# One hybrid layer step combining sparse attention, state-space recurrence and output projection

A Trainium2 kernel in Tile, and a series of changes to it. Each change is traced through the code, then its result is given.

The kernel runs one hybrid layer step for 512 prompt rows and 8 sample rows: projections, normalised and rotated attention, a state-space branch and an output projection. Work is written as Python generators such as `dense`, `ssm_all` and `sample`, which the helper `merge` interleaves, while many matmuls use high and low F32R halves through `mm3`. Tiles come from tagged pools with fixed slot counts, and PSUM banks are routed to tags by `ROUTE`. For the state-space part, small per-group constants live in slices that `part_of` cuts from two `ssm` tiles, and `ssm_tables` builds a phase table `E` of 64 block steps that `ssm_run` multiplies around a scan. Data dependences between engines are ordered by the waits that the framework derives from each tile's accesses, with `issue_after` adding chosen issue-order edges and `add_manual_dep`, called here with `AFTER`, adding chosen Sync dependences.

## The inputs

The reference program's inputs, by name, type and shape:

~~~text
x_prompt: float32 [1, 512, 1024]
x_sample: float32 [8, 1, 1024]
cache_kv: float32 [1, 80, 128, 4, 2, 64]
cache_win: float32 [1, 8, 512, 2, 2, 64]
state_ssm_re: float32 [1, 8, 32, 64]
state_ssm_im: float32 [1, 8, 32, 64]
page_table: int32 [8, 8]
norm_w: float32 [1, 1024]
w_in: float32 [1, 1024, 2840]
gate_b: float32 [1, 8, 3]
q_norm_w: float32 [1, 64]
k_norm_w: float32 [1, 3, 64]
cmp_pe: float32 [1, 2, 32, 64]
cmp_w1: float32 [1, 2, 2048, 128]
cmp_b1: float32 [1, 2, 128]
cmp_w2: float32 [1, 2, 128, 64]
ssm_lam_re: float32 [1, 32, 64]
ssm_lam_im: float32 [1, 32, 64]
ssm_log_step: float32 [1, 32]
ssm_b_re: float32 [1, 32, 64, 16]
ssm_b_im: float32 [1, 32, 64, 16]
ssm_c_re: float32 [1, 32, 16, 64]
ssm_c_im: float32 [1, 32, 16, 64]
ssm_d: float32 [1, 512]
w_glu: float32 [1, 512, 1024]
w_out: float32 [1, 1024, 1024]
~~~

## The kernel

This version passes the check below. Parts that the changes do not touch are left out, as marked.

~~~python
import math
from contextlib import ExitStack
import concourse.bass as bass
import concourse.tile as tile
from concourse import mybir
from concourse._compat import with_exitstack
F32 = mybir.dt.float32
F32R = mybir.dt.float32r
BF16 = mybir.dt.bfloat16
I32 = mybir.dt.int32
AF = mybir.ActivationFunctionType
ALU = mybir.AluOpType
AX = mybir.AxisListType
AFTER = mybir.DependencyInfo(mybir.DependencyClass.Sync, mybir.DependencyReason.DATA)
PSUM = bass.MemoryType.PSUM
DRAM = bass.MemoryType.DRAM
NEG = -1e30
EPS = 1e-6
NH, NP, NLD, NWH, NK, NK3, NS = 16, 5, 4, 8, 8, 2, 4
NWARM = 9
HW = 1040
KW = 576
C_ID, C_GRP, C_CAUS, C_CMASK, C_ROPE = 0, 128, 192, 320, 448
C_OK, C_OHB, C_ROPS, C_BLK, C_BASE, C_OHH, C_OHBT, C_DM, C_SEL = 512, 513, 545, 561, 577, 578, 586, 842, 858
NC_CST = 874
def dap(ap, off, dims):
    return bass.AP(tensor=ap.tensor, offset=ap.offset + off, ap=[list(d) for d in dims])
@with_exitstack
# ... lines 29 to 36 left out
):
    nc = tc.nc
    G, T = nc.gpsimd, nc.tensor
    class PsumFirst:
        def __init__(self, eng):
            self.eng = eng
        def __getattr__(self, name):
            f = getattr(self.eng, name)
            def call(*args, **kw):
                if any(getattr(a, "space", None) == PSUM for a in [*args[1:], *kw.values()]):
                    with tc.high_priority():
                        return f(*args, **kw)
                return f(*args, **kw)
            return call
    V, S = PsumFirst(nc.vector), PsumFirst(nc.scalar)
    big = ctx.enter_context(tc.tile_pool(name="big", bufs=1))
    sm = ctx.enter_context(tc.tile_pool(name="sm", bufs=1))
    dram = ctx.enter_context(tc.tile_pool(name="dram", bufs=1, space=DRAM))
    psum = ctx.enter_context(tc.tile_pool(name="psum", bufs=1, space=PSUM))
    cnt = [0]
    last = {}
    def nm(p):
        cnt[0] += 1
        return f"{p}{cnt[0]}"
    def ht(name, cols=1024, dt=F32, parts=128):
        return big.tile([parts, cols], dt, tag="H", name=nm(name), bufs=NH)
    def pt_(name, cols=1024, dt=F32, parts=128):
        return big.tile([parts, cols], dt, tag="P", name=nm(name), bufs=NP)
    def ld(name, cols=1024, dt=F32, parts=128):
        return big.tile([parts, cols], dt, tag="ld", name=nm(name), bufs=NLD)
    def wh(name, cols=1024):
        return big.tile([128, cols], F32R, tag="wh", name=nm(name), bufs=NWH)
    def st(shape, name, dt=F32, bufs=1, tag=None):
        n = nm(name)
        return sm.tile(shape, dt, tag=tag or n, name=n, bufs=bufs)
    def k2(name, cols=512, parts=128, dt=F32):
        return sm.tile([parts, cols], dt, tag="k2", name=nm(name), bufs=NK)
    def k3(name, cols=512, parts=128, dt=F32):
        return sm.tile([parts, cols], dt, tag="k3", name=nm(name), bufs=NK3)
    def k1(name, cols=128, parts=128, dt=F32):
        return sm.tile([parts, cols], dt, tag="k1", name=nm(name), bufs=NS)
    ROUTE = dict(a="a", tr="t", ac="c", ph="ph", qk="a", S="a", po="a", glu="a", wo="a", pc="a", pcv="a", pcT="t", pT="t", p2="c",
                 mixed="c", cmp="c", gpk="t", gx="t", gs="c", win="c", fin="c")
    BANKS = dict(a=3, t=2, c=2, ph=1)
    def pb(use):
        tag = ROUTE[use]
        return psum.tile([128, 512], F32, tag=tag, name=nm(tag), bufs=BANKS[tag])
    def split(hi, lo, src):
        S.copy(hi, src)
        V.tensor_tensor(lo, src, hi.bitcast(F32), op=ALU.subtract)
    def mm3(out, ah, al, bh, bl, start, stop):
        T.matmul(out, ah, bh, start=start, stop=False, skip_group_check=True)
        T.matmul(out, al, bh, start=False, stop=False, skip_group_check=True)
        T.matmul(out, ah, bl, start=False, stop=stop, skip_group_check=True)
    def run(*gens):
        for g in gens:
            for _ in g:
                pass
    def merge(*streams):
        done = [0] * len(streams)
        live = set(range(len(streams)))
        while live:
            i = min(live, key=lambda j: (done[j] + 0.5) / streams[j][1])
            done[i] += 1
            if next(streams[i][0], 0) == 0:
                live.discard(i)
    def chain(*gens):
        for g in gens:
            yield from g
# ... lines 106 to 124 left out
    def rstd_of(out, ssq, n, parts, cols):
        V.tensor_scalar(out, ssq, 1.0 / n, EPS, op0=ALU.mult, op1=ALU.add)
        return G.tensor_tensor(out, out, mhalf[:parts, :cols], op=ALU.pow)
# ... lines 128 to 135 left out
    def hh(k):
        return hTh[k // 2][:, 520 * (k % 2):520 * (k % 2) + 520]
    def hl(k):
        return hTl[k // 2][:, 520 * (k % 2):520 * (k % 2) + 520]
# ... lines 140 to 144 left out
    def rms_rows(rs, xtile, parts, on_v):
        ss = st([parts, 1], "ss", bufs=4, tag="ss")
        if on_v:
            V.scalar_tensor_tensor(xsq[1][:parts], xtile, 1.0, xtile, op0=ALU.mult, op1=ALU.mult, accum_out=ss)
        else:
            S.activation(xsq[0][:parts], xtile, AF.Square, accum_out=ss)
        last["pow"] = rstd_of(rs, ss, 1024, parts, 1)
# ... lines 152 to 167 left out
    def prep(c0, n=256, cols=None, use=None):
        return list(prep_steps(c0, n, cols, use))[-1]
# ... lines 170 to 208 left out
    for i in range(4):
        with tc.issue_after(last["l" if i % 2 else "h"].ins):
            rms_rows(rsd[:, i:i + 1], xts[i], 128, i % 2 == 1)
    p = pb("tr")
# ... lines 213 to 217 left out
    def chan_mm(W, evac_b, evac_a, first=False):
        A = pb("a")
# ... lines 220 to 226 left out
        for c2 in range(2):
            csl = slice(128 * c2, 128 * c2 + 128)
            B = pb("a")
# ... lines 230 to 238 left out
    scr_u = dram.tile([512, 528], F32, name="scr_u")
    scr_y = dram.tile([512, 520], F32, name="scr_y")
    scr_k = dram.tile([4, 240, 128], F32, name="scr_k")
    zt = k2("zt", 512, 112)
    with tc.issue_after(last["pow"].ins):
        G.memset(zt, 0.0)
        nc.gpsimd.dma_start(scr_k[:, 128:240, :].rearrange("q p n -> p q n"), zt.rearrange("p (q n) -> p q n", q=4))
    U = []
    def u_mm(wc, W):
        ts = [k3("uT", 528) for _ in range(2)]
        body = lambda t: t[:, 8:520].rearrange("p (s k) -> p k s", k=64)
        def evac_b(c2, B):
            V.tensor_tensor(body(ts[c2])[:, 32:64, :], B[:, 0:256].rearrange("p (k s) -> p k s", s=8),
                            rsT[:, 256:512].rearrange("p (k s) -> p k s", s=8), op=ALU.mult)
            V.tensor_copy(ts[c2][:, 0:8], B[:, 256:264])
            V.tensor_copy(ts[c2][:, 520:528], B[:, 256:264])
        def evac_a(A):
            for c2 in range(2):
                V.tensor_tensor(body(ts[c2])[:, 0:32, :], A[:, c2].rearrange("p (k s) -> p k s", s=8),
                                rsT[:, 0:256].rearrange("p (k s) -> p k s", s=8), op=ALU.mult)
        run(chan_mm(W, evac_b, evac_a, wc == 0))
        for c2 in range(2):
# ... lines 261 to 263 left out
            tv = ut.rearrange("p (g n) -> p g n", n=80)
            with tc.issue_after(last["pow"].ins):
                G.memset(ut, 0.0)
            for s in range(8):
                a, b = (0, 72) if s == 0 else ((8, 80) if s == 7 else (8, 72))
                src = scr_u[128 * ct:128 * ct + 128, 64 * s + a:64 * s + b].rearrange("(g c) n -> c g n", c=16)
                nc.sync.dma_start(tv[16 * s:16 * s + 16, :, a:b], src)
            U.append(tv)
    nc.sync.dma_start(cst[:, 128:NC_CST], cst_d[:, 128:NC_CST])
    nw4 = st([128, 4, 64], "nw4")
    nc.sync.dma_start(nw4[:, 0, :], dap(q_norm_w, 0, [[0, 128], [1, 64]]))
    nc.sync.dma_start(nw4[:, 1:4, :], dap(k_norm_w, 0, [[0, 128], [64, 3], [1, 64]]))
    V.tensor_scalar(nw4[:, 0, :], nw4[:, 0, :], 0.125, None, op0=ALU.mult)
    gb = st([128, 24], "gb")
    nc.sync.dma_start(gb, dap(gate_b, 0, [[0, 128], [1, 24]]))
    identb = st([128, 128], "identb", BF16)
    V.tensor_copy(identb, ident)
    identr = st([128, 128], "identr", F32R)
    V.tensor_copy(identr, ident)
    causb = st([128, 128], "causb", BF16)
    V.tensor_copy(causb, cst[:, C_CAUS:C_CAUS + 128])
    cmaskb = st([128, 4, 32], "cmaskb", BF16)
    V.tensor_copy(cmaskb.rearrange("p a b -> p (a b)"), cst[:, C_CMASK:C_CMASK + 128])
    kvt = [big.tile([128, 768], F32, tag="kv", name=f"kvt{i}", bufs=5) for i in range(4)]
    kvs = big.tile([8, 768], F32, tag="kv", name="kvs", bufs=5)
    qraw = [ht("qraw"), ht("qraw")]
    qsr = st([8, 512], "qsr", tag="Dm")
    gates = st([128, 5, 24], "gates")
    def rowset(i):
        if i < 4:
            return 128, kvt[i], qraw[i // 2][:, 512 * (i % 2):512 * (i % 2) + 512]
        return 8, kvs, qsr
    QKV = ((1024, 256), (1280, 256), (2048, 256), (2304, 256), (2560, 280))
    def put(i, c, src, copy):
        n, kv_, qk_ = rowset(i)
        if c < 2:
            copy(qk_[:, 256 * c:256 * c + 256], src[:, 0:256])
            return
        kd = c - 2
        copy(kv_[:, 256 * kd:256 * kd + 256], src[:, 0:256])
        if c == 4:
            if i < 4:
                V.scalar_tensor_tensor(gates[:, i, :], src[:, 256:280], rsd[:, i:i + 1], gb, op0=ALU.mult, op1=ALU.add)
            else:
                V.tensor_tensor(gates[:n, i, :], src[:, 256:280], gb[:n], op=ALU.add)
    def qkv_prep(c):
        n = QKV[c][1]
        pz = pb("ph")
        def use(raw, k0, nk):
            for k in range(k0, k0 + nk):
                q = k % 4
                T.matmul(pz[32 * q:32 * q + 8, :n], xsT[:, 8 * k:8 * k + 8], raw[:, k - k0], start=(k < 4), stop=(k >= 4),
                         skip_group_check=True, tile_position=(0, 32 * q))
        W = prep(*QKV[c], use=use)
# ... lines 318 to 323 left out
    def qkv_mm(c, W):
        n = QKV[c][1]
        for i in range(4):
            tsl = slice(128 * i, 128 * i + 128)
            if i % 2 == 0 or n > 256:
                acc = pb("a")
            o = 256 * (i % 2) if n == 256 else 0
            for k in range(8):
                mm3(acc[:, o:o + n], hh(k)[:, tsl], hl(k)[:, tsl], W[k][0], W[k][1], k == 0 and o == 0, k == 7)
            put(i, c, acc[:, o:o + n], lambda out, src: S.mul(out, src, rsd[:, i:i + 1]))
    pi = math.pi
    lsb = k2("lsb", 128, 16)
    V.tensor_copy(lsb.rearrange("p (a n) -> p a n", n=64), ls.unsqueeze(2).to_broadcast([16, 2, 64]))
    spT = st([128, 50], "spT")
    p = pb("ac")
# ... lines 339 to 344 left out
    so = [0, 0]
    def part_of(n, w):
        j = 0 if so[0] + n * w <= HW else 1
        o = so[j]
        so[j] += n * w
        return ssm[j][:, o:o + n * w].rearrange("p (a b) -> p a b", b=w)
    tb = part_of(16, 16)
    dt_, mag, ang, cs, sn, ar, ai, den, t1, t2, fr, fi, mag8, ur, ui, nr = [tb[:, j, :] for j in range(16)]
    hpi = st([128, 1], "hpi")
    V.memset(hpi, pi / 2)
    MAGIC = 12582912.0
    pw2 = st([128, 16], "pw2", I32)
    def exp_exact(out, x, n, r):
        V.tensor_scalar(n, x, 88.0, -87.0, op0=ALU.min, op1=ALU.max)
        V.tensor_copy(r, n)
        V.tensor_scalar(n, n, 1.0 / math.log(2.0), MAGIC, op0=ALU.mult, op1=ALU.add)
        V.tensor_scalar(n, n, MAGIC, None, op0=ALU.subtract)
        L1 = 0.693359375
        V.scalar_tensor_tensor(r, n, -L1, r, op0=ALU.mult, op1=ALU.add)
# ... lines 364 to 370 left out
        V.tensor_tensor(out, out, pw2.bitcast(F32), op=ALU.mult)
    exp_exact(dt_, spT[:, 34:50], t1, t2)
    V.tensor_tensor(nr, lr, dt_, op=ALU.mult)
    V.tensor_tensor(ang, li, dt_, op=ALU.mult)
    exp_exact(mag, nr, t1, t2)
    V.tensor_scalar(t2, ang, 1.0 / (2 * pi), MAGIC, op0=ALU.mult, op1=ALU.add)
    V.tensor_scalar(t2, t2, MAGIC, None, op0=ALU.subtract)
    C1, C2 = 6.28125, 0.0019350051879882812
    C3 = 2 * pi - C1 - C2
    V.scalar_tensor_tensor(t1, t2, -C1, ang, op0=ALU.mult, op1=ALU.add)
    V.scalar_tensor_tensor(t1, t2, -C2, t1, op0=ALU.mult, op1=ALU.add)
    V.scalar_tensor_tensor(t1, t2, -C3, t1, op0=ALU.mult, op1=ALU.add)
    PIF = 3.1415925
    V.tensor_scalar(ur, t1, 1536.0, None, op0=ALU.add)
    V.tensor_scalar(ur, ur, 1536.0, None, op0=ALU.subtract)
    V.tensor_tensor(ui, t1, ur, op=ALU.subtract)
    V.tensor_scalar(t1, t1, PIF, -PIF, op0=ALU.min, op1=ALU.max)
    S.activation(sn, t1, AF.Sin)
    V.scalar_tensor_tensor(t2, t1, -1.0, t1, op0=ALU.mult, op1=ALU.max)
    S.activation(cs, t2, AF.Sin, bias=hpi, scale=-1.0)
    kk8 = st([128, 18], "kk8")
    V.tensor_scalar(kk8[:, 0:16], cst[:, C_BLK:C_BLK + 16], 8.0, None, op0=ALU.mult)
    V.memset(kk8[:, 16:17], 128.0)
    V.memset(kk8[:, 17:18], 256.0)
    UW = [part_of(16, 18), st([128, 16, 18], "UW")]
    gk = lambda t: t.rearrange("p (g k) -> p g k", k=18)
    th_, tn = k2("th", 288), k2("tn", 288)
    kb = kk8.unsqueeze(1).to_broadcast([128, 16, 18])
    V.tensor_tensor(gk(th_), ur.unsqueeze(2).to_broadcast([128, 16, 18]), kb, op=ALU.mult)
    V.tensor_scalar(tn, th_, 1.0 / (2 * pi), MAGIC, op0=ALU.mult, op1=ALU.add)
    V.tensor_scalar(tn, tn, MAGIC, None, op0=ALU.subtract)
    V.scalar_tensor_tensor(th_, tn, -C1, th_, op0=ALU.mult, op1=ALU.add)
    V.scalar_tensor_tensor(th_, tn, -C2, th_, op0=ALU.mult, op1=ALU.add)
    V.scalar_tensor_tensor(th_, tn, -C3, th_, op0=ALU.mult, op1=ALU.add)
    V.tensor_tensor(gk(tn), ui.unsqueeze(2).to_broadcast([128, 16, 18]), kb, op=ALU.mult)
    V.tensor_tensor(th_, th_, tn, op=ALU.add)
    V.tensor_scalar(th_, th_, PIF, -PIF, op0=ALU.min, op1=ALU.max)
    S.activation(UW[1].rearrange("p g k -> p (g k)"), th_, AF.Sin)
    V.scalar_tensor_tensor(tn, th_, -1.0, th_, op0=ALU.mult, op1=ALU.max)
    S.activation(UW[0].rearrange("p g k -> p (g k)"), tn, AF.Sin, bias=hpi, scale=-1.0)
    V.tensor_tensor(ar, mag, cs, op=ALU.mult)
    V.tensor_tensor(ai, mag, sn, op=ALU.mult)
    V.tensor_tensor(den, lr, lr, op=ALU.mult)
    V.tensor_tensor(t1, li, li, op=ALU.mult)
    V.tensor_tensor(den, den, t1, op=ALU.add)
    V.reciprocal(den, den)
    V.tensor_scalar(nr, ar, 1.0, None, op0=ALU.subtract)
    V.tensor_tensor(t1, nr, lr, op=ALU.mult)
    V.tensor_tensor(t2, ai, li, op=ALU.mult)
    V.tensor_tensor(t1, t1, t2, op=ALU.add)
    V.tensor_tensor(fr, t1, den, op=ALU.mult)
    V.tensor_tensor(t1, ai, lr, op=ALU.mult)
    V.tensor_tensor(t2, nr, li, op=ALU.mult)
    V.tensor_tensor(t1, t1, t2, op=ALU.subtract)
    V.tensor_tensor(fi, t1, den, op=ALU.mult)
    def cmul(eng, orr, oi, xr, xi, yr, yi, s1, s2):
        eng.tensor_tensor(s1, xr, yr, op=ALU.mult)
        eng.tensor_tensor(s2, xi, yi, op=ALU.mult)
        eng.tensor_tensor(orr, s1, s2, op=ALU.subtract)
        eng.tensor_tensor(s1, xr, yi, op=ALU.mult)
        eng.tensor_tensor(s2, xi, yr, op=ALU.mult)
        eng.tensor_tensor(oi, s1, s2, op=ALU.add)
    pwr, pwi, pni = part_of(9, 16), part_of(9, 16), st([128, 9, 16], "pni", tag="pni")
    scra, scrb = part_of(4, 16), part_of(4, 16)
    V.memset(pwr[:, 8], 1.0)
    V.memset(pwi[:, 8], 0.0)
    V.tensor_copy(pwr[:, 7], ar)
    V.tensor_copy(pwi[:, 7], ai)
    cmul(V, pwr[:, 6], pwi[:, 6], ar, ai, ar, ai, scra[:, 0], scrb[:, 0])
    bc = lambda t, e, n: t[:, e:e + 1].to_broadcast([128, n, 16])
    cmul(V, pwr[:, 4:6], pwi[:, 4:6], pwr[:, 6:8], pwi[:, 6:8], bc(pwr, 6, 2), bc(pwi, 6, 2), scra[:, 0:2], scrb[:, 0:2])
    cmul(V, pwr[:, 0:4], pwi[:, 0:4], pwr[:, 4:8], pwi[:, 4:8], bc(pwr, 4, 4), bc(pwi, 4, 4), scra[:, 0:4], scrb[:, 0:4])
    V.tensor_scalar(pni, pwi, -1.0, None, op0=ALU.mult)
    V.tensor_tensor(mag8, mag, mag, op=ALU.mult)
    V.tensor_tensor(mag8, mag8, mag8, op=ALU.mult)
    V.tensor_tensor(mag8, mag8, mag8, op=ALU.mult)
    CTr, CTi, CNi = part_of(16, 16), part_of(16, 16), st([128, 16, 16], "CNi", tag="CNi")
    for src, ct_ in ((c_re, CTr), (c_im, CTi)):
        cn = k2("cn", 256).rearrange("p (q n) -> p q n", n=64)
        nc.sync.dma_start(cn, src[0].rearrange("(q g) c n -> (g c) q n", q=4))
        p = pb("ac")
        for q in range(4):
            T.transpose(p[:64, 128 * q:128 * q + 128], cn[:, q, :], ident)
        pv = p[:64, :].rearrange("p (a b c) -> p a b c", b=2, c=16)
        for g2 in range(2):
            S.copy(ct_[64 * g2:64 * g2 + 64], pv[:, :, g2, :])
    V.tensor_scalar(CNi, CTi, -1.0, None, op0=ALU.mult)
    br_t, bi_t = k2("br", 256), k2("bi", 256)
    g3 = lambda t: t.rearrange("p (g c) -> p g c", c=16)
    nc.sync.dma_start(g3(br_t), b_re[0].rearrange("(a b) n c -> (b n) a c", b=2))
    nc.sync.dma_start(g3(bi_t), b_im[0].rearrange("(a b) n c -> (b n) a c", b=2))
    bbr, bbi = part_of(16, 16), part_of(16, 16)
    cmul(V, bbr, bbi, g3(br_t), g3(bi_t), fr.unsqueeze(2).to_broadcast([128, 16, 16]),
         fi.unsqueeze(2).to_broadcast([128, 16, 16]), g3(k2("bs", 256)), g3(k2("bs", 256)))
    h0 = st([128, 2, 8, 16], "h0", tag="h0")
    for a, src in enumerate((state_re, state_im)):
# ... lines 467 to 473 left out
    Dm = st([128, 512], "Dm", tag="fT1")
    nc.sync.dma_start(Dm[96:128], dap(ssm_d, 0, [[0, 32], [1, 512]]))
    V.tensor_tensor(Dm[96:128].rearrange("p (g c) -> p g c", c=16), Dm[96:128].rearrange("p (g c) -> p g c", c=16),
                    cst[96:128, C_DM:C_DM + 16].unsqueeze(1).to_broadcast([32, 32, 16]), op=ALU.mult)
    def ssm_tables(sq):
        gs = slice(4 * sq, 4 * sq + 4)
        P_ = pt_("P")
        Pr, Pi, pt1, pt2 = P_[:, 0:512], P_[:, 512:1024], k2("pt"), k2("pt")
        def v4(t):
            return t.rearrange("p (g s c) -> p g s c", s=8, c=16)
        def pw4(t, e0):
            return t[:, e0:e0 + 8, gs].rearrange("p e g -> p g e").unsqueeze(3).to_broadcast([128, 4, 8, 16])
        def c4(t):
            return t[:, gs].unsqueeze(2).to_broadcast([128, 4, 8, 16])
        V.tensor_tensor(v4(pt1), pw4(pwr, 1), c4(bbr), op=ALU.mult)
        G.tensor_tensor(v4(pt2), pw4(pni, 1), c4(bbi), op=ALU.mult)
# ... lines 490 to 495 left out
        for g2 in range(2):
            sl = slice(64 * g2, 64 * g2 + 64)
            S.copy(cb[sl, 0, :, g2, :], CTr[sl, gs])
            S.copy(cb[sl, 1, :, g2, :], CNi[sl, gs])
        WX = pt_("WX")
        for a in range(2):
# ... lines 502 to 518 left out
        V.tensor_tensor(k3_[96:128], k3_[96:128], Dm[96:128, 128 * sq:128 * sq + 128].rearrange("p (g c) -> p g c", c=16),
                        op=ALU.add)
        nc.sync.dma_start(scr_k[sq, 0:128, :], ktc)
        WY = pt_("WY")
        w1_, w2_ = k2("wt"), k2("wt")
        V.tensor_tensor(v4(w1_), pw4(pwr, 0), c4(CTr), op=ALU.mult)
        G.tensor_tensor(v4(w2_), pw4(pni, 0), c4(CTi), op=ALU.mult)
        V.tensor_tensor(WY[:, 0:512], w1_, w2_, op=ALU.add)
        V.tensor_tensor(v4(w1_), pw4(pni, 0), c4(CTr), op=ALU.mult)
        G.tensor_tensor(v4(w2_), pw4(pwr, 0), c4(CNi), op=ALU.mult)
        V.tensor_tensor(WY[:, 512:1024], w1_, w2_, op=ALU.add)
        E = k2("E").rearrange("p (a g k) -> p a g k", a=2, k=64)
        for a in range(2):
            G.tensor_copy(E[:, a, :, 0:16], UW[a][:, gs, 0:16])
        es = k2("es").rearrange("p (b a g k) -> p b a g k", b=2, a=2, k=32)
        for w, j in ((16, 16), (32, 17)):
            for b in range(2):
                V.tensor_tensor(es[:, b, :, :, 0:w], E[:, :, :, 0:w], UW[b][:, gs, j:j + 1].unsqueeze(1)
                                .to_broadcast([128, 2, 4, w]), op=ALU.mult)
            V.tensor_tensor(E[:, 0, :, w:2 * w], es[:, 0, 0, :, 0:w], es[:, 1, 1, :, 0:w], op=ALU.subtract)
            V.tensor_tensor(E[:, 1, :, w:2 * w], es[:, 0, 1, :, 0:w], es[:, 1, 0, :, 0:w], op=ALU.add)
        return WX, WY, E
    def ssm_run(sq, tabs):
        gs = slice(4 * sq, 4 * sq + 4)
        WX, WY, E = tabs
        coef = k2("coef", 256)
        coefv = coef.rearrange("p (g k) -> p g k", k=64)
        S.copy(coefv, mag8[:, gs].unsqueeze(2).to_broadcast([128, 4, 64]))
        G.memset(coefv[:, :, 0:1], 0.0)
        X = k2("Xc", 576).rearrange("p (a g n) -> p a g n", a=2, n=72)
        for a in range(2):
            p = pb("ac")
            for gp in range(4):
                for g2 in range(2):
# ... lines 553 to 558 left out
        gc = k2("gc")
        p4 = lambda t: t.rearrange("p (a g k) -> p a g k", a=2, k=64)
        A, B, C = p4(ga[:, 0:512]), p4(ga[:, 512:1024]), p4(gc)
        ebc = lambda a: E[:, a:a + 1].to_broadcast([128, 2, 4, 64])
        V.tensor_tensor(A, X[:, :, :, 0:64], ebc(0), op=ALU.mult)
        V.tensor_tensor(C, X[:, :, :, 0:64], ebc(1), op=ALU.mult)
        V.tensor_tensor(A[:, 0], A[:, 0], C[:, 1], op=ALU.add)
        V.tensor_tensor(A[:, 1], A[:, 1], C[:, 0], op=ALU.subtract)
        TT = pt_("TT")
        nc.sync.dma_start(TT.rearrange("p (t n) -> p t n", n=128), dap(scr_k, 240 * 128 * sq, [[128, 128], [16 * 128, 8], [1, 128]]))
        for a in range(2):
            V.tensor_tensor_scan(ga[:, 512 + 256 * a:768 + 256 * a], coef, ga[:, 256 * a:256 * a + 256], 0.0, op0=ALU.mult,
# ... lines 571 to 573 left out
        HB = k2("HB", 576).rearrange("p (a g n) -> p a g n", a=2, n=72)
        G.tensor_copy(HB[:, :, :, 0:8], h0[:, :, :, gs].rearrange("p a b g -> p a g b"))
        G.memset(HB[:, :, :, 8:9], 0.0)
        for a, op in enumerate((ALU.subtract, ALU.add)):
            V.tensor_tensor(HB[:, a, :, 9:72], A[:, a, :, 0:63], C[:, 1 - a, :, 0:63], op=op)
            V.tensor_tensor(hfin[:, a, gs].unsqueeze(2), A[:, a, :, 63:64], C[:, 1 - a, :, 63:64], op=op)
        S.copy(hs[:, :, :, gs], X[:, :, :, 64:72].rearrange("p a g b -> p a b g"))
        ysb = ga[:, 0:576]
        py = [pb("tr"), pb("tr")]
# ... lines 583 to 623 left out
    def norm_rope(i):
# ... lines 625 to 644 left out
        for h0_, h1_ in ((0, 8), (8, 14)):
            if h0_ == 0:
                x1, x2 = qh[:, :, 0:8], qh[:, :, 8:16]
                e = lambda t: t
                bc = lambda t: t.unsqueeze(1).to_broadcast([n, 8, 8])
            else:
                x1, x2 = kh[:, :, :, 0:8], kh[:, :, :, 8:16]
                e = lambda t: t.rearrange("p (k g) d -> p k g d", g=2)
                bc = lambda t: t.unsqueeze(1).unsqueeze(1).to_broadcast([n, 3, 2, 8])
            cos, sin = bc(cst[:n, o:o + 8]), bc(cst[:n, o + 8:o + 16])
            r_ = [e(rp[:, a, h0_:h1_]) for a in range(4)]
            V.tensor_tensor(r_[0], x1, cos, op=ALU.mult)
            G.tensor_tensor(r_[1], x2, sin, op=ALU.mult)
            V.tensor_tensor(r_[2], x2, cos, op=ALU.mult)
            G.tensor_tensor(r_[3], x1, sin, op=ALU.mult)
            V.tensor_tensor(x1, r_[0], r_[1], op=ALU.subtract)
            last["nr"] = V.tensor_tensor(x2, r_[2], r_[3], op=ALU.add)
        if i < 4:
            nc.sync.dma_start(kvp_rows[128 * i:128 * i + 128], kv_[:, 0:512])
# ... lines 664 to 669 left out
    sg = [[ht("sg"), ht("sg")] for _ in range(2)]
    sgv = lambda j, ct: sg[j][ct // 2][:, 512 * (ct % 2):512 * (ct % 2) + 512]
    sgS = [st([128, 4, 8], "sgS") for _ in range(2)]
    def gate_prep(i):
        j, wc = i // 2, i % 2
        if j == 0:
            return prep(512 + 256 * wc)
        return prep(0, 256, [(128 * r2 + 64 * g, 1536 + 64 * (4 * g + 2 * wc + r2), 64) for r2 in range(2) for g in range(2)])
    def gate_mm(i, W):
        j, wc = i // 2, i % 2
        def evac_b(c2, B):
            V.tensor_tensor(sgv(j, 2 * wc + c2)[:, 256:512], B[:, 0:256], rsT[:, 256:512], op=ALU.mult)
            S.copy(sgS[j][:, 2 * wc + c2], B[:, 256:264])
        def evac_a(A):
            V.tensor_tensor(sg[j][wc].rearrange("p (c n) -> p c n", c=2)[:, :, 0:256], A,
                            rsT[:, 0:256].unsqueeze(1).to_broadcast([128, 2, 256]), op=ALU.mult)
        yield from chan_mm(W, evac_b, evac_a)
    def silu2(z, th):
        S.activation(th, z, AF.Tanh, scale=0.5)
        V.scalar_tensor_tensor(z, th, 1.0, z, op0=ALU.add, op1=ALU.mult)
    def silu_gates(j):
        for ct in range(4):
            silu2(sgv(j, ct), k3("th"))
            yield 1
    def ssm_all():
        tab = ssm_tables(0)
        yield 1
        for sq in range(4):
            nxt = ssm_tables(sq + 1) if sq < 3 else None
            yield 1
            ssm_run(sq, tab)
            tab = nxt
            yield 1
        ssm_states()
    def dense():
        qp = qkv_prep
        W2 = qp(2)
        u_mm(1, Wu[1])
        W3 = qp(3)
        yield 1
        qkv_mm(2, W2)
        W4 = qp(4)
        yield 1
        qkv_mm(3, W3)
        W0 = qp(0)
        yield 1
        qkv_mm(4, W4)
        W1 = qp(1)
        for sl in (gates[:, 0:4, :], gates[:8, 4, :]):
            S.activation(sl, sl, AF.Tanh, scale=0.5)
            V.tensor_scalar(sl, sl, 0.5, 0.5, op0=ALU.mult, op1=ALU.add)
        yield 1
        qkv_mm(0, W0)
        Wg = [gate_prep(0)]
        yield 1
        qkv_mm(1, W1)
        Wg.append(gate_prep(1))
        norm_rope(4)
# ... lines 728 to 743 left out
    QB = st([128, 4, 2, 32], "QB", tag="CNi")
    V.memset(QB, 0.0)
    KN = st([128, 2, 8], "KN")
# ... lines 747 to 758 left out
    QT = [[ht("QT", 1024, F32R) for _ in range(2)] for _ in range(2)]
    KT = [[ht("KT", 1024, F32R) for _ in range(2)] for _ in range(2)]
    QTv = lambda g, r: QT[g][r // 2][:, 512 * (r % 2):512 * (r % 2) + 512]
    KTv = lambda g, a: KT[g][a].rearrange("p (k n) -> p k n", k=2)
    def qk_tile(i):
        _, kv_, q_ = rowset(i)
        qs = pt_("qs", 1024, F32R).rearrange("p (h a d) -> p h a d", a=2, d=64)
        qh = q_.rearrange("p (h d) -> p h d", d=64)
        S.copy(qs[:, :, 0, :], qh)
        V.tensor_tensor(qs[:, :, 1, :], qh, qs[:, :, 0, :].bitcast(F32), op=ALU.subtract)
        ks = pt_("ks", 1024, F32R).rearrange("p (k g a e d) -> p k g a e d", k=2, g=2, a=2, d=64)
        for kd in range(2):
            kz = kv_[:, 256 * kd + 256:256 * kd + 384].rearrange("p (g d) -> p g d", g=2).unsqueeze(2).to_broadcast([128, 2, 2, 64])
            S.copy(ks[:, kd, :, 0], kz)
            V.tensor_tensor(ks[:, kd, :, 1], kz, ks[:, kd, :, 0].bitcast(F32), op=ALU.subtract)
        for g in range(2):
            p = pb("qk")
# ... lines 776 to 791 left out
    def load_y():
        for q2 in range(2):
            raw = pt_("yT", 1040)
            nc.sync.dma_start(raw.rearrange("p (q n) -> p q n", n=520),
                              scr_y[256 * q2:256 * q2 + 256].rearrange("(q p) n -> p q n", p=128))
            yTh.append(ht("yTh", 1040, F32R))
            yTl.append(ht("yTl", 1040, F32R))
            split(yTh[q2], yTl[q2], raw)
    def glu(ct):
# ... lines 801 to 808 left out
        for n, t0 in ((264, 0), (256, 4)):
            A = [None, None]
# ... lines 811 to 828 left out
    def load_w1(tile_):
        r = [[tile_("W1r") for _ in range(2)] for _ in range(2)]
        for kd in range(2):
            for a in range(2):
                nc.sync.dma_start(r[kd][a].rearrange("p (j h) -> p j h", h=128),
                                  cmp_w1[0, kd, 1024 * a:1024 * a + 1024].rearrange("(j r) h -> r j h", r=128))
        return r
# ... lines 836 to 840 left out
    GC = math.sqrt(2.0 / math.pi)
    def gelu2(out, pin, n, bias):
        xb, x2 = k3("gx"), k3("gx2")
        for kd in range(2):
            S.activation(xb[:, n * kd:n * kd + n], pin(kd), AF.Identity, bias=bias[:, kd:kd + 1])
        xx, yy = xb[:, :2 * n], x2[:, :2 * n]
        S.activation(yy, xx, AF.Square)
        V.tensor_scalar(yy, yy, 0.044715, 1.0, op0=ALU.mult, op1=ALU.add)
        V.tensor_tensor(yy, yy, xx, op=ALU.mult)
        S.activation(yy, yy, AF.Tanh, scale=GC)
        V.scalar_tensor_tensor(out, yy, 1.0, xx, op0=ALU.add, op1=ALU.mult)
# ... lines 852 to 911 left out
    def attention(i):
# ... lines 913 to 954 left out
        def mixed():
            p = pb("mixed")
            for r in range(4):
                T.transpose(p[:, 128 * r:128 * r + 128], onorm[:, 128 * r:128 * r + 128], ident)
            for hf in range(2):
                o = sg4[hf][:, :, qsl]
                V.scalar_tensor_tensor(o, p[:, 256 * hf:256 * hf + 256].rearrange("p (r n) -> p r n", n=128), 0.5, o,
                                       op0=ALU.mult, op1=ALU.mult)
        for g in range(2):
            P = []
            for r in range(4):
                mx = st([128, 2], "mx", bufs=4, tag="mx")
                pS = []
                for brs in ([slice(0, 2)] if n <= 256 else [slice(0, 1), slice(1, 2)]):
                    m = brs.stop - brs.start
                    bank = pb("S").rearrange("p (b n) -> p b n", b=m)[:, :, :n]
                    for a in range(2):
                        T.matmul(bank, QTv(g, r)[:, qsl], KTv(g, a)[:, brs, :n], start=(a == 0), stop=False, skip_group_check=True)
                    T.matmul(bank[:, :, n - 128:n], identb, causb.unsqueeze(1).to_broadcast([128, m, 128]), start=False, stop=True,
                             skip_group_check=True)
                    pS += [bank[:, b] for b in range(m)]
                    V.tensor_reduce(mx[:, brs], bank, axis=AX.X, op=ALU.max, negate=True)
                prv = pt_("P").rearrange("p (b n) -> p b n", b=2)
                for br in range(2):
                    S.activation(prv[:, br, :n], pS[br], AF.Exp, bias=mx[:, br:br + 1],
                                 accum_out=den_[:, 1 + br, 4 * g + r:4 * g + r + 1])
                P.append(prv)
# ... lines 982 to 992 left out
            for kt in range(i + 2):
# ... lines 994 to 1002 left out
                if kt:
                    with tc.high_priority():
                        for br in range(2):
# ... lines 1006 to 1008 left out
                            if br == 0:
                                tc.add_manual_dep(mm.ins, behind[kt - 1][1][1].ins.name, AFTER, reason="pair of column tiles")
                if kt <= i:
                    yield 1
            oT = k2("oT")
            last["att"] = S.copy(oT, po)
            while after_pv:
                after_pv.pop()()
            after_qk.append(lambda g=g, oT=oT: gated(g, oT))
    snew = st([64, 8], "snew")
    gr3 = st([64, 4, 3], "gr3")
    idx = st([128, 8, 4], "idx", I32)
    ckv = cache_kv[0].rearrange("f (a j) k g d -> (f a) (j k g d)", j=2)
    XT = {}
    def sample_setup():
        pn = pb("cmp")
        for pr_ in range(4):
            for b2 in range(2):
                T.matmul(pn[32 * b2:32 * b2 + 32, 2 * pr_:2 * pr_ + 2], QB[:, pr_, b2, :], KN[:, :, 2 * pr_ + b2], start=True,
                         stop=True, skip_group_check=True, tile_position=(0, 32 * b2))
        V.tensor_copy(snew, pn[0:64, 0:8])
        pg = pb("cmp")
        for pr_ in range(4):
            T.matmul(pg[0:64, 24 * pr_:24 * pr_ + 24], cst[:8, C_OHBT + 64 * pr_:C_OHBT + 64 * pr_ + 64], gates[:8, 4, :],
                     start=True, stop=True, skip_group_check=True)
        grow = k1("grow", 96, 64).rearrange("p (a k h) -> p a k h", k=3, h=8)
        V.tensor_tensor(grow, pg[0:64, 0:96].rearrange("p (a h k) -> p a k h", h=8, k=3),
                        cst[:64, C_OHH:C_OHH + 8].unsqueeze(1).unsqueeze(1).to_broadcast([64, 4, 3, 8]), op=ALU.mult)
        V.tensor_reduce(gr3, grow, axis=AX.X, op=ALU.add)
        pti = st([128, 8], "pti", I32)
        with tc.issue_after(last["load"].ins):
            for b in range(8):
                nc.sync.dma_start(pti[:, b:b + 1], dap(page_table, 8 * b, [[1, 8], [0, 16], [1, 1]]))
        for jq in range(4):
            V.tensor_scalar(idx[:, :, jq], pti, 64.0, cst[:, C_BASE:C_BASE + 1], op0=ALU.mult, op1=ALU.add)
            if jq:
                V.tensor_scalar(idx[:, :, jq], idx[:, :, jq], float(jq), None, op0=ALU.add)
        for kd in range(2):
            for n_ in ("h", "l"):
                XT[kd, n_] = st([128, 2, 258], "XT", F32R, tag="U", bufs=4)
                with tc.issue_after(last["nr"].ins):
                    V.memset(XT[kd, n_][:, :, 256:258].bitcast(F32), 0.0)
    def gather_pair(pr_, out):
        Vs = [ht("Vs") for _ in range(2)]
        Vs = [t.rearrange("p (j n) -> p j n", n=128) for t in Vs]
        Ssl = st([128, 513], "Ssl", bufs=2, tag="Ssl")
        V.memset(Ssl[64:128, 512:513], NEG)
        V.tensor_copy(Ssl[0:64, 512:513], snew[:, 2 * pr_:2 * pr_ + 1])
        ph = pb("ph")
        ph3 = ph.rearrange("p (k n) -> p k n", k=2)
        kTs = []
        gts = {}
        def load(jq):
            pk2 = pb("gpk")
            gts[jq] = []
            for b2 in range(2):
                gt_ = ld("kvg")
                G.indirect_dma_start(out=gt_, out_offset=None, in_=ckv,
                                     in_offset=bass.IndirectOffsetOnAxis(ap=idx[:, 2 * pr_ + b2, jq:jq + 1], axis=0))
                gf = gt_.rearrange("p (j n) -> p j n", n=512)
                G.tensor_copy(Vs[b2][:, 2 * jq:2 * jq + 2, :], gf[:, :, 384:512])
                xr_ = k2("xr")
                V.tensor_copy(xr_.rearrange("p (q j d) -> p j q d", q=4, d=64),
                                                  gt_.rearrange("p (j q d) -> p j q d", j=2, d=64)[:, :, 0:4, :])
                for j in range(2):
                    o = 256 * b2 + 128 * j
                    T.transpose(pk2[:, o:o + 128], gf[:, j, 256:384], ident)
                gts[jq].append(xr_)
            kT = k2("kT")
            kTs.append((kT, (S.copy if jq % 2 else V.tensor_copy)(kT, pk2)))
        def transposed(jq, kd):
            p = pb("gx")
            for g in range(2):
                for b2 in range(2):
                    o = 256 * kd + 128 * g
                    T.transpose(p[:, 256 * g + 128 * b2:256 * g + 128 * b2 + 128], gts[jq][b2][:, o:o + 128], ident)
            xh, xl = XT[kd, "h"], XT[kd, "l"]
            p3 = p.rearrange("p (n e) -> p e n", e=2)
            S.copy(xh[:, :, 0:256], p3)
            V.tensor_tensor(xl[:, :, 0:256], p3, xh[:, :, 0:256].bitcast(F32), op=ALU.subtract)
        def scores(jq):
            pS1 = pb("gs")
            with tc.high_priority():
                for j in range(2):
                    for b2 in range(2):
                        o = 64 * j + 32 * b2
                        mm = T.matmul(pS1[o:o + 32, 0:256], QB[:, pr_, b2, :], kTs[jq - 1 + j][0][:, 256 * b2:256 * b2 + 256],
                                      start=True, stop=True, skip_group_check=True, tile_position=(0, o))
                        if j == 0:
                            tc.add_manual_dep(mm.ins, kTs[jq][1].ins.name, AFTER, reason="four column tiles")
            V.tensor_copy(Ssl[:, 256 * (jq // 2):256 * (jq // 2) + 256], pS1[:, 0:256])
        def products(jq, kd):
            xh, xl = XT[kd, "h"], XT[kd, "l"]
            for part in range(3):
                for e in range(2):
                    wsl = slice(128 * (4 * e + jq), 128 * (4 * e + jq) + 128)
                    for a in range(2):
                        T.matmul(ph3[:, kd], (W1l if part == 1 else W1h)[kd][a][:, wsl], (xl if part == 2 else xh)[:, e, a:a + 256],
                                 start=(jq == 0 and kd == 0 and part == 0 and e == 0 and a == 0),
                                 stop=(jq == 3 and part == 2 and e == 1 and a == 1), skip_group_check=True)
                if part:
                    yield 1
# ... lines 1111 to 1278 left out
    def wo_rows(raw, half, c0, n):
        rv = raw.rearrange("p (k n) -> p k n", n=n)
        if half == 0:
            nc.scalar.dma_start(rv, w_out[0, 0:512, c0:c0 + n].rearrange("(k p) n -> p k n", p=128))
        else:
            for g in range(2):
                o = 512 + 256 * g
                nc.scalar.dma_start(rv[64 * g:64 * g + 64], w_out[0, o:o + 256, c0:c0 + n].rearrange("(r d) n -> d r n", d=64))
    ys = pt_("ys", 1024, F32, 8)
    def wo_load(q):
        W = [None] * 2
        for half in (1, 0):
            raw = pt_("wo") if q < 2 else ld("wo")
            hi, lo = (ht("woh", 1024, F32R), ht("wol", 1024, F32R)) if q % 2 else (wh("woh"), wh("wol"))
            wo_rows(raw, half, 256 * q, 256)
            split(hi, lo, raw)
            W[half] = hi, lo, raw
        return W
    def wo_sample(q, W):
        pz = pb("ph")
        for half in range(2):
            raw = W[half][2]
            for k4 in range(4):
                T.matmul(pz[32 * k4:32 * k4 + 8, 0:256], mixS[:, 4 * half + k4], raw[:, 256 * k4:256 * k4 + 256], start=(half == 0),
                         stop=(half == 1), skip_group_check=True, tile_position=(0, 32 * k4))
        o = ys[:, 256 * q:256 * q + 256]
        for k4 in range(4):
            V.tensor_tensor(o, pz[32 * k4:32 * k4 + 8, 0:256], o, op=ALU.add)
# ... lines 1307 to 1327 left out
    def mix_split(j):
        mixh[j], mixl[j] = ht("mixh", 1024, F32R), ht("mixl", 1024, F32R)
        split(mixh[j], mixl[j], mix[j])
    def shift_window(bs):
        with tc.issue_after(last["att"].ins):
            for b in bs:
                nc.scalar.dma_start(win_sample[0, b, 0:511].rearrange("s k g d -> s (k g d)"),
                                    cw[b, 1:512].rearrange("s k g d -> s (k g d)"))
# ... lines 1336 to 1339 left out
    def sample_pair(pr_):
        g = gather_pair(pr_, gat[pr_])
        f = finish_pair(pr_ - 1, gat[pr_ - 1], win[pr_ - 1]) if pr_ else iter(())
        for i_, _ in enumerate(g):
            yield 1
            if i_ % 2:
                next(f, 0)
        yield from f
        yield from window_scores(pr_, win[pr_])
# ... lines 1349 to 1372 left out
    def sample():
        yield from compress_prompt()
        for i in range(4):
            yield from sample_pair(i)
        wo_first.extend(wo_load(0))
        yield from finish_pair(3, gat[3], win[3])
# ... lines 1379 to 1381 left out
    W = [wo_first, wo_load(1)]
# ... lines 1383 to 1389 left out
_INS = ['x_prompt', 'x_sample', 'cache_kv', 'cache_win', 'state_ssm_re', 'state_ssm_im', 'page_table',
# ... lines 1391 to 1393 left out
_OUTS = [((1, 512, 1024), 'float32'), ((8, 1, 1024), 'float32'), ((1, 1, 512, 4, 2, 64), 'float32'),
# ... lines 1395 to 1430 left out
def kernel(**inputs):
# ... lines 1432 to 1438 left out
    for name, a in [(n, inputs[n]) for n in _INS] + [("constants", _constants())]:
        a = _np.ascontiguousarray(a)
        arrays[f"in_{name}_dram"] = a
        args.append(nc.dram_tensor(f"in_{name}_dram", a.shape, _mybir.dt.from_np(a.dtype), kind="ExternalInput").ap())
    for i, (shape, dtype) in enumerate(_OUTS):
        dt = _mybir.dt.from_np(_np.dtype(dtype))
        args.append(nc.dram_tensor(f"out_{i}_dram", shape, dt, kind="ExternalOutput").ap())
# ... lines 1446 to 1450 left out
~~~

## The check

Each version is built for the chip and then run in the instruction-level simulator with its race detector on. The run must end, and the outputs must be finite and agree with the reference within bounds. A version can fail by a data race (a PSUM bank conflict among them), a semaphore race, a deadlock, NaN or inf, wrong values, a read of memory that it has not written, or a refusal by the build. The simulator fills memory that was never written with NaN and refuses most reads of bytes that still belong to an earlier tile. Tile gives a tile its slot at its first write; tiles of one tag take their slots in the order in which the code first writes them, while other ready work may be reordered; a deadlock over slots is found when the kernel is built.

## Change 1, to the kernel above

~~~diff
--- before.py
+++ after.py
@@ -381,8 +381,7 @@
     V.scalar_tensor_tensor(t1, t2, -C2, t1, op0=ALU.mult, op1=ALU.add)
     V.scalar_tensor_tensor(t1, t2, -C3, t1, op0=ALU.mult, op1=ALU.add)
     PIF = 3.1415925
-    V.tensor_scalar(ur, t1, 1536.0, None, op0=ALU.add)
-    V.tensor_scalar(ur, ur, 1536.0, None, op0=ALU.subtract)
+    V.tensor_scalar(ur, t1, 1536.0, 1536.0, op0=ALU.add, op1=ALU.subtract)
     V.tensor_tensor(ui, t1, ur, op=ALU.subtract)
     V.tensor_scalar(t1, t1, PIF, -PIF, op0=ALU.min, op1=ALU.max)
     S.activation(sn, t1, AF.Sin)
~~~

The two vector instructions that add 1536.0 to t1 and subtract it again to form ur become one tensor_scalar that applies both operations. Two things are to be checked: whether the sum is rounded to fp32 before the subtraction inside the fused instruction, and whether ur and ui still split t1 so that the products with kk8 in th_ and tn keep their accuracy.

`V.tensor_scalar` takes t1, applies `op0=ALU.add` with 1536.0 and then `op1=ALU.subtract` with 1536.0. The Trainium skill's VectorE page describes the datapath as chained slices, each a full fp32 ALU whose output feeds the next, so the subtraction receives an fp32 sum. t1 has had its whole turns removed, so |t1| is at most about pi and the sum lies between 1532 and 1540, where fp32 spacing is 2^-13. Taking 1536 off such a value is exact. The fused line therefore makes ur a multiple of 2^-13, the value that the two lines made.

`V.tensor_tensor(ui, t1, ur, op=ALU.subtract)` stands after the write of ur and before the clamp that overwrites t1. The remainder is at most 2^-14 and representable, so ur + ui equals t1. ur needs at most 15 significant bits; its products with 128.0 and 256.0 in kk8 are exact, and any factor of up to nine bits stays inside 24. ui times 256 is at most 2^-6, so rounding in tn is under 2^-30. The split keeps its accuracy.

Verdict: it passes the check.

Result: the version passed the check.

## Change 2, on top of change 1

~~~diff
--- before.py
+++ after.py
@@ -381,32 +381,10 @@
     V.scalar_tensor_tensor(t1, t2, -C2, t1, op0=ALU.mult, op1=ALU.add)
     V.scalar_tensor_tensor(t1, t2, -C3, t1, op0=ALU.mult, op1=ALU.add)
     PIF = 3.1415925
-    V.tensor_scalar(ur, t1, 1536.0, 1536.0, op0=ALU.add, op1=ALU.subtract)
-    V.tensor_tensor(ui, t1, ur, op=ALU.subtract)
     V.tensor_scalar(t1, t1, PIF, -PIF, op0=ALU.min, op1=ALU.max)
     S.activation(sn, t1, AF.Sin)
     V.scalar_tensor_tensor(t2, t1, -1.0, t1, op0=ALU.mult, op1=ALU.max)
     S.activation(cs, t2, AF.Sin, bias=hpi, scale=-1.0)
-    kk8 = st([128, 18], "kk8")
-    V.tensor_scalar(kk8[:, 0:16], cst[:, C_BLK:C_BLK + 16], 8.0, None, op0=ALU.mult)
-    V.memset(kk8[:, 16:17], 128.0)
-    V.memset(kk8[:, 17:18], 256.0)
-    UW = [part_of(16, 18), st([128, 16, 18], "UW")]
-    gk = lambda t: t.rearrange("p (g k) -> p g k", k=18)
-    th_, tn = k2("th", 288), k2("tn", 288)
-    kb = kk8.unsqueeze(1).to_broadcast([128, 16, 18])
-    V.tensor_tensor(gk(th_), ur.unsqueeze(2).to_broadcast([128, 16, 18]), kb, op=ALU.mult)
-    V.tensor_scalar(tn, th_, 1.0 / (2 * pi), MAGIC, op0=ALU.mult, op1=ALU.add)
-    V.tensor_scalar(tn, tn, MAGIC, None, op0=ALU.subtract)
-    V.scalar_tensor_tensor(th_, tn, -C1, th_, op0=ALU.mult, op1=ALU.add)
-    V.scalar_tensor_tensor(th_, tn, -C2, th_, op0=ALU.mult, op1=ALU.add)
-    V.scalar_tensor_tensor(th_, tn, -C3, th_, op0=ALU.mult, op1=ALU.add)
-    V.tensor_tensor(gk(tn), ui.unsqueeze(2).to_broadcast([128, 16, 18]), kb, op=ALU.mult)
-    V.tensor_tensor(th_, th_, tn, op=ALU.add)
-    V.tensor_scalar(th_, th_, PIF, -PIF, op0=ALU.min, op1=ALU.max)
-    S.activation(UW[1].rearrange("p g k -> p (g k)"), th_, AF.Sin)
-    V.scalar_tensor_tensor(tn, th_, -1.0, th_, op0=ALU.mult, op1=ALU.max)
-    S.activation(UW[0].rearrange("p g k -> p (g k)"), tn, AF.Sin, bias=hpi, scale=-1.0)
     V.tensor_tensor(ar, mag, cs, op=ALU.mult)
     V.tensor_tensor(ai, mag, sn, op=ALU.mult)
     V.tensor_tensor(den, lr, lr, op=ALU.mult)
@@ -430,7 +408,7 @@
         eng.tensor_tensor(s2, xi, yr, op=ALU.mult)
         eng.tensor_tensor(oi, s1, s2, op=ALU.add)
     pwr, pwi, pni = part_of(9, 16), part_of(9, 16), st([128, 9, 16], "pni", tag="pni")
-    scra, scrb = part_of(4, 16), part_of(4, 16)
+    scra, scrb = part_of(10, 16), part_of(4, 16)
     V.memset(pwr[:, 8], 1.0)
     V.memset(pwi[:, 8], 0.0)
     V.tensor_copy(pwr[:, 7], ar)
@@ -443,6 +421,25 @@
     V.tensor_tensor(mag8, mag, mag, op=ALU.mult)
     V.tensor_tensor(mag8, mag8, mag8, op=ALU.mult)
     V.tensor_tensor(mag8, mag8, mag8, op=ALU.mult)
+    t3, t4 = [t[:, 0] for t in (part_of(1, 16), part_of(1, 16))]
+    u4r, u4i = scra[:, 8], scra[:, 9]
+    cmul(G, ur, ui, cs, sn, cs, sn, t3, t4)
+    cmul(G, u4r, u4i, ur, ui, ur, ui, t3, t4)
+    cmul(G, ur, ui, u4r, u4i, u4r, u4i, t3, t4)
+    uw = [st([128, 2, 16], "uw") for j in range(6)]
+    G.tensor_copy(uw[0][:, 0], ur)
+    G.tensor_copy(uw[0][:, 1], ui)
+    for j in range(6):
+        wr, wi = uw[j][:, 0], uw[j][:, 1]
+        if j:
+            vr, vi = uw[j - 1][:, 0], uw[j - 1][:, 1]
+            cmul(G, wr, wi, vr, vi, vr, vi, t3, t4)
+        G.tensor_tensor(t3, wr, wr, op=ALU.mult)
+        G.tensor_tensor(t4, wi, wi, op=ALU.mult)
+        G.tensor_tensor(t3, t3, t4, op=ALU.add)
+        G.tensor_scalar(t3, t3, -0.5, 1.5, op0=ALU.mult, op1=ALU.add)
+        G.tensor_tensor(wr, wr, t3, op=ALU.mult)
+        G.tensor_tensor(wi, wi, t3, op=ALU.mult)
     CTr, CTi, CNi = part_of(16, 16), part_of(16, 16), st([128, 16, 16], "CNi", tag="CNi")
     for src, ct_ in ((c_re, CTr), (c_im, CTi)):
         cn = k2("cn", 256).rearrange("p (q n) -> p q n", n=64)
@@ -527,15 +524,18 @@
         G.tensor_tensor(v4(w2_), pw4(pwr, 0), c4(CNi), op=ALU.mult)
         V.tensor_tensor(WY[:, 512:1024], w1_, w2_, op=ALU.add)
         E = k2("E").rearrange("p (a g k) -> p a g k", a=2, k=64)
-        for a in range(2):
-            G.tensor_copy(E[:, a, :, 0:16], UW[a][:, gs, 0:16])
+        V.memset(E[:, 0, :, 0:1], 1.0)
+        V.memset(E[:, 1, :, 0:1], 0.0)
+        V.tensor_copy(E[:, :, :, 1:2], uw[0][:, :, gs].unsqueeze(3))
         es = k2("es").rearrange("p (b a g k) -> p b a g k", b=2, a=2, k=32)
-        for w, j in ((16, 16), (32, 17)):
+        w, j = 2, 1
+        while w < 64:
             for b in range(2):
-                V.tensor_tensor(es[:, b, :, :, 0:w], E[:, :, :, 0:w], UW[b][:, gs, j:j + 1].unsqueeze(1)
-                                .to_broadcast([128, 2, 4, w]), op=ALU.mult)
+                V.tensor_tensor(es[:, b, :, :, 0:w], E[:, :, :, 0:w], uw[j][:, b:b + 1, gs].to_broadcast([128, 2, 4])
+                                .unsqueeze(3).to_broadcast([128, 2, 4, w]), op=ALU.mult)
             V.tensor_tensor(E[:, 0, :, w:2 * w], es[:, 0, 0, :, 0:w], es[:, 1, 1, :, 0:w], op=ALU.subtract)
             V.tensor_tensor(E[:, 1, :, w:2 * w], es[:, 0, 1, :, 0:w], es[:, 1, 0, :, 0:w], op=ALU.add)
+            w, j = 2 * w, j + 1
         return WX, WY, E
     def ssm_run(sq, tabs):
         gs = slice(4 * sq, 4 * sq + 4)
~~~

The sine-evaluated UW table is replaced by gpsimd repeated squaring of cs and sn into six renormalised uw tiles, from which E is built by doubling. Two things are to be checked: whether the phase error of cs and sn, multiplied by the squarings, leaves E accurate enough for the bounds, and whether part_of keeps the larger scra, t3, t4 and later slices disjoint and inside ssm.

`cs` and `sn` come from `AF.Sin`, for which the Trainium skill's page on ScalarE gives a 4 ULP budget, 2.4e-7 just under one. Three `cmul(G, ...)` calls reach power 8, `uw[0]` to `uw[5]` hold powers 8 to 256, and the doubling with w = 2, 4, 8, 16, 32 and j = 1 to 5 fills 64 columns with powers 8k, at most 504. The phase error becomes about 504 × 2.4e-7 = 1.2e-4 rad, and squaring roundings add the same order. The version it starts from multiplied the fp32 rounding of `ang` by the same 504. The factor 1.5 - 0.5|w|² removes length drift at every power, so E stays of unit length with phases right to a few 1e-4.

In `ssm[0]`, tb takes columns 0:256, pwr to 400, pwi to 544, scra to 704, scrb to 768, t3 to 784 and t4 to 800. CTr would end at 1056, above `HW` = 1040, so CTr, CTi, bbr and bbi fill `ssm[1]` to 1024, the same columns as in the version it starts from. u4r and u4i are rows 8 and 9 of scra, while the vector `cmul` calls use rows 0 to 3. All slices are disjoint and inside.

Verdict: it passes the check.

Result: the version passed the check.

## Change 3, to the kernel above

This one passes the check and is taken as given; later changes start from it.

~~~diff
--- before.py
+++ after.py
@@ -274,6 +274,7 @@
     nc.sync.dma_start(nw4[:, 0, :], dap(q_norm_w, 0, [[0, 128], [1, 64]]))
     nc.sync.dma_start(nw4[:, 1:4, :], dap(k_norm_w, 0, [[0, 128], [64, 3], [1, 64]]))
     V.tensor_scalar(nw4[:, 0, :], nw4[:, 0, :], 0.125, None, op0=ALU.mult)
+    pti = st([128, 8], "pti", I32)
     gb = st([128, 24], "gb")
     nc.sync.dma_start(gb, dap(gate_b, 0, [[0, 128], [1, 24]]))
     identb = st([128, 128], "identb", BF16)
@@ -712,6 +713,9 @@
         yield 1
         qkv_mm(3, W3)
         W0 = qp(0)
+        with tc.issue_after(last["load"].ins):
+            for b in range(8):
+                nc.sync.dma_start(pti[:, b:b + 1], dap(page_table, 8 * b, [[1, 8], [0, 16], [1, 1]]))
         yield 1
         qkv_mm(4, W4)
         W1 = qp(1)
@@ -1035,14 +1039,11 @@
         V.tensor_tensor(grow, pg[0:64, 0:96].rearrange("p (a h k) -> p a k h", h=8, k=3),
                         cst[:64, C_OHH:C_OHH + 8].unsqueeze(1).unsqueeze(1).to_broadcast([64, 4, 3, 8]), op=ALU.mult)
         V.tensor_reduce(gr3, grow, axis=AX.X, op=ALU.add)
-        pti = st([128, 8], "pti", I32)
-        with tc.issue_after(last["load"].ins):
-            for b in range(8):
-                nc.sync.dma_start(pti[:, b:b + 1], dap(page_table, 8 * b, [[1, 8], [0, 16], [1, 1]]))
-        for jq in range(4):
-            V.tensor_scalar(idx[:, :, jq], pti, 64.0, cst[:, C_BASE:C_BASE + 1], op0=ALU.mult, op1=ALU.add)
-            if jq:
-                V.tensor_scalar(idx[:, :, jq], idx[:, :, jq], float(jq), None, op0=ALU.add)
+        with tc.issue_after(last["nr"].ins):
+            for jq in range(4):
+                V.tensor_scalar(idx[:, :, jq], pti, 64.0, cst[:, C_BASE:C_BASE + 1], op0=ALU.mult, op1=ALU.add)
+                if jq:
+                    V.tensor_scalar(idx[:, :, jq], idx[:, :, jq], float(jq), None, op0=ALU.add)
         for kd in range(2):
             for n_ in ("h", "l"):
                 XT[kd, n_] = st([128, 2, 258], "XT", F32R, tag="U", bufs=4)
~~~

## Change 4, on top of change 3

~~~diff
--- before.py
+++ after.py
@@ -382,9 +382,6 @@
     V.scalar_tensor_tensor(t1, t2, -C2, t1, op0=ALU.mult, op1=ALU.add)
     V.scalar_tensor_tensor(t1, t2, -C3, t1, op0=ALU.mult, op1=ALU.add)
     PIF = 3.1415925
-    V.tensor_scalar(ur, t1, 1536.0, None, op0=ALU.add)
-    V.tensor_scalar(ur, ur, 1536.0, None, op0=ALU.subtract)
-    V.tensor_tensor(ui, t1, ur, op=ALU.subtract)
     V.tensor_scalar(t1, t1, PIF, -PIF, op0=ALU.min, op1=ALU.max)
     S.activation(sn, t1, AF.Sin)
     V.scalar_tensor_tensor(t2, t1, -1.0, t1, op0=ALU.mult, op1=ALU.max)
~~~

The three vector instructions that split the reduced angle t1 into ur and ui are deleted, while the code around them stays as it was. Two things are to be checked: whether ur and ui are written before the products that fill th_ and tn read them, and whether UW, computed from th_, still holds finite cosines and sines of the intended multiples of the angle when ssm_tables builds E.

`tb = part_of(16, 16)` is the first slice handed out, columns 0 to 255 of `ssm[0]`, cut into sixteen rows of 16. ur is row 13, columns 208 to 223, and ui is row 14, columns 224 to 239. part_of returns a view and writes nothing. From there to the first product the rows written are dt_, nr, ang, mag, t1, t2, sn and cs; the three deleted lines were the writers of ur and ui. `V.tensor_tensor(gk(th_), ur.unsqueeze(2).to_broadcast([128, 16, 18]), kb, op=ALU.mult)` still reads row 13. There is no write for it to wait on, and the bytes of `ssm[0]` that it reads were never filled.

Every element of UW depends on that product: tn is computed from th_, and the reduced th_ goes into `AF.Sin`. The read of ui in `gk(tn)` is a second fault, met later, because that line overwrites a tn which the preceding lines derive from th_ and read. On a chip the fault is real too: stale SBUF words would become the phases in E.

Verdict: it reads memory that it has not written, or goes out of bounds.

Result: the version read memory that it had not written, or went out of bounds.

~~~text
RuntimeError: Attempt to read data for sbuf tensor ssm75_305 (id: 72) accessed memory that's uninitialized
~~~
